# A change to a kernel

A Trainium2 kernel in Tile. Each change is traced through the code before it is run; then its result is given, and at the end why.

## The inputs

From the reference program:

~~~python
D_MODEL = 1024
BATCH = 1
SEQ = 1024
DEPTH = 2
N_MIXERS = 2
GRID_W = 64
EPS = 1e-6
ATT_HEADS = 8
ATT_KV_HEADS = 2
ATT_HEAD_DIM = 128
ATT_GROUP = ATT_HEADS // ATT_KV_HEADS
ATT_Q_BLOCK = 128
ROPE_THETA = 10000.0
ATT_Q_W = ATT_HEADS * ATT_HEAD_DIM
ATT_KV_W = ATT_KV_HEADS * ATT_HEAD_DIM
ATT_IN_W = 2 * ATT_Q_W + 2 * ATT_KV_W
GDN_QK_HEADS = 8
GDN_V_HEADS = 16
GDN_DK = 128
GDN_DV = 128
GDN_CONV = 5
GDN_CHUNK = 64
GDN_QK_W = GDN_QK_HEADS * GDN_DK
GDN_V_W = GDN_V_HEADS * GDN_DV
GDN_CONV_W = 2 * GDN_QK_W + GDN_V_W
GDN_IN_W = GDN_CONV_W + GDN_V_W + 4 * GDN_V_HEADS
D_FF = 2816
FFN_CONV = 3
kernel_name = "hybrid_axial_gqa_gated_deltanet_convffn_encoder"
_drawn_inputs = setup_inputs
def setup_inputs(seed: int = 0) -> dict:
    key = jax.random.key(seed)
    ks = jax.random.split(key, 24)
    n_attn = (DEPTH + N_MIXERS - 1) // N_MIXERS
    n_gdn = DEPTH // N_MIXERS
    f32 = jnp.float32
    def w(k, shape, fan_in):
        return jax.random.normal(k, shape, f32) * (fan_in ** -0.5)
    def gain(k, shape):
        return 1.0 + 0.02 * jax.random.normal(k, shape, f32)
    a_log = jnp.log(jax.random.uniform(ks[12], (n_gdn, 2, GDN_V_HEADS), f32, 1.0, 16.0))
    dt = jnp.exp(jax.random.uniform(ks[13], (n_gdn, 2, GDN_V_HEADS), f32,
                                    float(np.log(1e-3)), float(np.log(1e-1))))
    dt_bias = dt + jnp.log(-jnp.expm1(-dt))
    return {
        "x": jax.random.normal(ks[0], (BATCH, SEQ, D_MODEL), f32),
        "norm_mix": gain(ks[1], (DEPTH, D_MODEL)),
        "norm_ffn": gain(ks[2], (DEPTH, D_MODEL)),
        "norm_final": gain(ks[3], (D_MODEL,)),
        "attn_w_in": w(ks[4], (n_attn, D_MODEL, ATT_IN_W), D_MODEL),
        "attn_q_norm": gain(ks[5], (n_attn, ATT_HEAD_DIM)),
        "attn_k_norm": gain(ks[6], (n_attn, ATT_HEAD_DIM)),
        "attn_w_out": w(ks[7], (n_attn, ATT_Q_W, D_MODEL), ATT_Q_W),
        "gdn_w_in": w(ks[8], (n_gdn, D_MODEL, GDN_IN_W), D_MODEL),
        "gdn_conv_w": w(ks[9], (n_gdn, GDN_CONV, GDN_CONV_W), GDN_CONV),
        "gdn_conv_b": 0.02 * jax.random.normal(ks[10], (n_gdn, GDN_CONV_W), f32),
        "gdn_a_log": a_log,
        "gdn_dt_bias": dt_bias,
        "gdn_o_norm": gain(ks[14], (n_gdn, GDN_DV)),
        "gdn_w_out": w(ks[15], (n_gdn, GDN_V_W, D_MODEL), GDN_V_W),
        "ffn_w_up": w(ks[16], (DEPTH, D_MODEL, 2 * D_FF), D_MODEL),
        "ffn_conv_w": w(ks[17], (DEPTH, FFN_CONV, 2 * D_FF), FFN_CONV),
        "ffn_conv_b": 0.02 * jax.random.normal(ks[18], (DEPTH, 2 * D_FF), f32),
        "ffn_w_down": w(ks[19], (DEPTH, D_FF, D_MODEL), D_FF),
    }
def setup_inputs(seed=0):
    import zlib
    import numpy as np
    out = dict(_drawn_inputs(seed))
    spreads = {}
    factors = {'norm_mix': 3.372,
     'norm_final': 9.017,
     'attn_q_norm': 8.0,
     'attn_k_norm': 8.0,
     'gdn_conv_b': 3.17,
     'gdn_o_norm': 16.215,
     'norm_ffn': 4.991,
     'ffn_conv_b': 5.049}
    for name, (base, spread) in spreads.items():
        noise = np.random.default_rng([zlib.crc32(name.encode()), seed]).standard_normal(out[name].shape)
        drawn = base * np.exp(spread * noise) if base else spread * noise
        out[name] = __import__('jax').numpy.asarray(drawn.astype(out[name].dtype))
    for name, factor in factors.items():
        out[name] = (out[name] * factor).astype(out[name].dtype)
    return out
~~~

## The kernel

This version passes the check below. Parts that the changes do not touch are left out, as marked.

~~~python
from contextlib import ExitStack, contextmanager
from functools import partial
import numpy as np
import concourse.bass as bass
import concourse.tile as tile
from concourse import mybir
from concourse.bass_utils import run_bass_kernel_spmd
F32 = mybir.dt.float32
F32R = mybir.dt.float32r
F16 = mybir.dt.float16
AF = mybir.ActivationFunctionType
ALU = mybir.AluOpType
AX = mybir.AxisListType
PSUM = bass.MemoryType.PSUM
DRAM = bass.MemoryType.DRAM
P = 128
S = 1024
D = 1024
KT = D // P
NC = S // P
# ... lines 21 to 27 stand in the diff
HALVES = (slice(0, H2), slice(H2, S))
PARTS = (slice(0, H2), slice(H2, H2 + 2 * P), slice(H2 + 2 * P, S))
Q32 = [slice(32 * i, 32 * i + 32) for i in range(4)]
def flat(t):
    return t.rearrange("p a b -> p (a b)")
class Trunk:
    def __init__(self, ctx, tc, ap):
        self.tc, self.nc, self.ap = tc, tc.nc, ap
        nc = self.nc
        pool = lambda **k: ctx.enter_context(tc.tile_pool(reuse_waits="tile", **k))
        tc.cur_priority += 1000000
        self.const = pool(name="const", bufs=1)
        self.dram = pool(name="dram", bufs=1, space=DRAM)
        self.mm = pool(name="mm", bufs=2, space=PSUM)
        self.ring = "sp"
        self.wp = pool(name="wp", bufs=3)
        self.bp = pool(name="base", bufs=1)
        self.ones = self.const.tile([P, 1], F32, name="ones")
        nc.vector.memset(self.ones, 1.0)
        self.ident = self.load("ident", [P, P])
        self.power = self.const.tile([P, 16], F32, name="power")
        nc.vector.memset(self.power, -0.5)
        self.gain_mix = self.load("norm_mix", [P, 2, KT])
        self.gain_ffn = self.load("norm_ffn", [P, 2, KT])
        self.gain_final = self.load("norm_final", [P, KT])
    def load(self, name, shape, pool=None, src=None, bufs=None):
        t = (pool or self.const).tile(list(shape), F32, name=name, bufs=bufs)
        self.nc.sync.dma_start(out=t, in_=self.ap[name] if src is None else src)
        return t
    def base(self, i, dtype=F32R):
        return self.bp.tile([P, S], dtype, name=f"base{i}")
    def big(self):
        return self.mm.tile([P, S], F32, name="mm")
    def bank(self):
        return getattr(self, self.ring).tile([P, H2], F32, name=self.ring)
# ... lines 63 to 69 left out
    def banks(self, **bufs):
        ctx = ExitStack()
        for n, b in bufs.items():
            setattr(self, n, ctx.enter_context(self.tc.tile_pool(reuse_waits="tile", name=n, bufs=b, space=PSUM)))
        return ctx
    def spill(self, name, src, shape=(P, S)):
        t = self.dram.tile(list(shape), F32, name=name)
        self.nc.sync.dma_start(out=t, in_=src)
        return t
    def spill_h(self, name, parts=HALVES):
        t = [self.dram.tile([P, S], F32, name=f"{name}{k}") for k in range(KT)]
# ... lines 81 to 84 left out
    def split(self, src, hi, lo, engine=None):
        self.nc.scalar.copy(out=hi, in_=src)
        (engine or self.nc.vector).tensor_tensor(out=lo, in0=src, in1=hi.bitcast(F32), op=ALU.subtract)
    def weights(self, src, raws=None):
        kt, n = src.shape[1], src.shape[2]
        step = H2 // n
        out = []
        for k in range(0, kt, step):
            c = min(step, kt - k)
            raw = (raws or self.wp).tile([P, H2], F32, name="w_raw", bufs=RAWS if raws else 2)[:, :c * n]
            hi, lo = (t[:, :c * n] for t in self.pair(self.wp, "w", H2))
            self.nc.sync.dma_start(out=raw, in_=src[:, k:k + c].rearrange("p k n -> p (k n)"))
            self.split(raw, hi, lo)
            out += [(hi[:, i * n:(i + 1) * n], lo[:, i * n:(i + 1) * n]) for i in range(c)]
        return out
    def dense(self, acc, w, ys, halves=HALVES, first=True, last=True):
        n = len(ys)
        one = len(halves) == 1
        for k, ((hi, lo), (yh, yl)) in enumerate(zip(w, ys)):
            for t, (a, y) in enumerate(((hi, yh), (hi, yl), (lo, yh))):
                for hs in halves:
                    self.nc.tensor.matmul(acc if one else acc[:, hs], lhsT=a, rhs=y[:, hs],
                                          start=(first and k + t == 0), stop=(last and k == n - 1 and t == 2))
# ... lines 108 to 110 left out
    def pair(self, pool, tag="y", w=S):
        return (pool.tile([P, w], F32R, name=tag + "h"), pool.tile([P, w], F32R, name=tag + "l"))
# ... lines 113 to 129 left out
    def squares(self, x, cs, k):
        nc = self.nc
        if k == 0:
            nc.scalar.activation(out=self.ssq[:, cs], in_=x, func=AF.Square)
        else:
            sq = self.sqp.tile([P, H2], F32, name="sq", bufs=2)[:, :cs.stop - cs.start]
            nc.scalar.activation(out=sq, in_=x, func=AF.Square)
            nc.vector.tensor_tensor(out=self.ssq[:, cs], in0=self.ssq[:, cs], in1=sq, op=ALU.add)
# ... lines 138 to 145 left out
    def norm(self, h, gain, ys=None, out=None, between=None, tmp=None):
        nc = self.nc
        for i, hs in enumerate(HALVES):
            if i and between:
                between()
            with self.ahead(1 - i):
                if i and between:
                    accs = self.bank(), self.bank()
                else:
                    acc = self.big()
                    accs = [acc[:, b] for b in HALVES]
# ... lines 157 to 164 left out
    def rope(self, acc, gain, swap_gain, sq, tmp):
        nc = self.nc
        raw = tmp.tile([P, S], F32, name="t")
        sw = tmp.tile([P, S], F32, name="t")
        nc.scalar.copy(out=raw, in_=acc)
# ... lines 170 to 176 left out
    def attention(self):
        nc, tc, ap = self.nc, self.tc, self.ap
        w = ap["attn_in"]
        with ExitStack() as ctx, ExitStack() as right:
            kv = right.enter_context(tc.tile_pool(reuse_waits="tile", name="kv", bufs=1, side="right"))
            tmp = right.enter_context(tc.tile_pool(reuse_waits="tile", name="tmp", bufs=5, side="right"))
# ... lines 183 to 188 left out
            qd, gd = [], []
            with tc.tile_pool(reuse_waits="tile", name="yp", bufs=KT) as yp, tc.tile_pool(reuse_waits="tile", name="rp", bufs=1) as rp:
# ... lines 191 to 200 left out
                ys = [self.pair(yp) for _ in range(KT)]
# ... lines 202 to 211 left out
                def keys(j, r, sq):
# ... lines 213 to 216 left out
                    for i, hs in enumerate(HALVES):
                        bc = self.spread(rk[:, 4 * i:4 * i + 4])
                        nc.vector.tensor_tensor(out=r[:, hs], in0=r[:, hs], in1=bc, op=ALU.mult)
                    self.split(r, *kp)
                    ks.append(kp)
                def queries(h, acc):
                    sq = tmp.tile([P, S], F32, name="t")
                    r = self.rope(acc, gains[:, 0:1], gains[:, 1:2], sq, tmp)
                    tot = self.bank()
# ... lines 226 to 229 left out
                def gate(h, acc):
                    sg = tmp.tile([P, S], F32, name="t")
                    nc.scalar.activation(out=sg, in_=acc, func=AF.Sigmoid)
                    gd.append(self.spill(f"gd{h}", sg))
                for j in range(2):
                    self.half_dense(acc[j], w[NH + j], ys, 1)
                first = turned(0, acc[0])
                accs = [self.bank() for _ in range(4)]
                for k in range(0, KT, 2):
                    for (hi, lo), (yh, yl) in zip(self.weights(ap["attn_v"][:, k:k + 2]), ys[k:k + 2]):
                        for i in range(NC):
                            for n, (a, b) in enumerate(((yh, hi), (yl, hi), (yh, lo))):
                                nc.tensor.matmul(accs[i // 2][:, i % 2 * 256:(i % 2 + 1) * 256],
                                                 lhsT=a[:, i * P:(i + 1) * P], rhs=b, start=(yh is ys[0][0] and i % 2 + n == 0),
                                                 stop=(yh is ys[-1][0] and i % 2 == 1 and n == 2))
                for i in range(4):
                    self.split(accs[i], flat(vh[:, 2 * i:2 * i + 2]), flat(vl[:, 2 * i:2 * i + 2]))
                keys(*first)
                last = lambda: keys(*turned(1, acc[1]))
                for h in range(NH):
                    q = proj(h)
                    last()
                    last = partial(queries, h, q)
                acc = proj(NH + 2)
                last()
                heads = Heads(self, qd, gd, ks, vh, vl, scale, tmp)
                heads.first()
# ... lines 257 to 259 left out
            olo = ctx.enter_context(tc.tile_pool(reuse_waits="tile", name="olo", bufs=1))
            with tc.tile_pool(reuse_waits="tile", name="qp", bufs=2) as qp, tc.tile_pool(reuse_waits="tile", name="pt", bufs=4) as ptp:
                ys = heads.run(olo, qp, ptp)
            right.close()
            self.out_proj(lambda m: ap["attn_out"][m], ys, lambda m: ap["xT"][m])
    def out_proj(self, w, ys, res):
        self.open_operands()
        self.open_h()
        with self.tc.tile_pool(reuse_waits="tile", name="ot", bufs=2) as ot:
            for cs in PARTS:
                n = cs.stop - cs.start
                for m0 in (0, 4):
                    accs = [self.bank()[:, :n] for _ in range(4)]
                    for k0, k1 in ((0, 4), (4, KT)) if cs.start + m0 == 0 else ((0, KT),):
                        for m in range(m0, m0 + 4):
                            wm = self.weights(w(m)[:, k0:k1], ot)
                            self.dense(accs[m - m0], wm, ys[k0:k1], [cs], first=(k0 == 0), last=(k1 == KT))
                            if k1 == KT:
                                r = ot.tile([P, H2], F32, name="res")[:, :n]
                                self.nc.sync.dma_start(out=r, in_=res(m)[:, cs])
                                self.nc.vector.tensor_tensor(out=self.h[m][:, cs], in0=accs[m - m0], in1=r, op=ALU.add)
                                self.squares(self.h[m][:, cs], cs, m)
    def open_operands(self):
        self.ops = ExitStack()
# ... lines 284 to 319 stand in the diff
        w = self.weights(ap["gdn_ab"])
        for hs in HALVES:
            acc = self.bank()[:64]
            self.dense(acc, w, ys, [hs])
            nc.scalar.copy(out=rows[:, hs], in_=acc)
        acc = self.bank()
        for n in range(NC):
            nc.tensor.transpose(out=acc[:, n * 64:(n + 1) * 64], in_=rows[:, n * P:(n + 1) * P],
                                identity=self.ident[:64, :64])
        ab = acc.rearrange("p (n d a j v) -> p d a j n v", n=NC, d=2, a=2, v=2)
        heads = lambda t: t.rearrange("p (j n v) -> p j n v", j=8, n=NC)
        every = lambda t: t.rearrange("p (j v) -> p j v", v=2).unsqueeze(2).broadcast_to([P, 8, NC, 2])
        dtb = self.load("dtb", [P, 2, 16], dp, ap["gdn_dt"].partition_broadcast(P))
        alog = self.load("alog", [P, 2, 16], dp, ap["gdn_alog"].partition_broadcast(P))
        tri = dp.tile([P, 4, P], F32, name="pr", bufs=6)[:, :2]
        nc.sync.dma_start(out=tri, in_=ap["tri"])
# ... lines 336 to 339 left out
        for d in range(2):
            nc.vector.tensor_tensor(out=heads(x[:, 0, d]), in0=ab[:, d, 0], in1=every(dtb[:, d]), op=ALU.add)
# ... lines 342 to 344 left out
        t = [flat(work()) for _ in range(4)]
        nc.vector.scalar_tensor_tensor(out=t[0], in0=xf, scalar=-1.0, in1=xf, op0=ALU.mult, op1=ALU.max)
        nc.scalar.activation(out=t[0], in_=t[0], func=AF.Exp, scale=-1.0)
        nc.vector.tensor_scalar(out=t[1], in0=t[0], scalar1=1.0, scalar2=None, op0=ALU.add)
        nc.scalar.activation(out=t[2], in_=t[1], func=AF.Ln)
        nc.vector.tensor_scalar(out=t[3], in0=t[1], scalar1=-1.0, scalar2=None, op0=ALU.add)
        nc.vector.tensor_tensor(out=t[0], in0=t[0], in1=t[3], op=ALU.subtract)
        nc.vector.reciprocal(out=t[1], in_=t[1])
        nc.vector.tensor_tensor(out=t[0], in0=t[0], in1=t[1], op=ALU.mult)
        nc.vector.tensor_tensor(out=t[0], in0=t[0], in1=t[2], op=ALU.add)
        nc.vector.scalar_tensor_tensor(out=sp.rearrange("p a d m -> p (a d m)"), in0=xf, scalar=0.0, in1=t[0],
                                       op0=ALU.max, op1=ALU.add)
# ... lines 357 to 360 left out
        acc = self.bank()
# ... lines 362 to 370 left out
        nc.vector.scalar_tensor_tensor(out=flat(self.ebias), in0=sp[:, 1].rearrange("p d m -> p (d m)"),
                                       scalar=-1.0, in1=flat(gc), op0=ALU.mult, op1=ALU.subtract)
        nc.scalar.activation(out=flat(self.egl), in_=tot, func=AF.Exp)
        nc.vector.tensor_tensor(out=t[0][:, :2 * P], in0=tot, in1=flat(self.ebias), op=ALU.add)
        nc.scalar.activation(out=flat(self.yds), in_=t[0][:, :2 * P], func=AF.Exp)
        rows = self.bank()
# ... lines 377 to 379 left out
        nc.scalar.copy(out=flat(rs), in_=rows[:, :2 * P])
        self.grow = self.dram.tile([2, P, P], F32, name="grow")
# ... lines 382 to 392 left out
    def gdn_in(self, j, ys, tmp, dp, begun=None):
# ... lines 394 to 401 left out
        def put(i, t):
            nc.sync.dma_start(out=pk[:, :, i].rearrange("n p c -> p n c"), in_=t.rearrange("p (n c) -> p n c", n=NC))
# ... lines 404 to 461 left out
    def decay(self, j, d, kks, qks, dp):
        nc = self.nc
        ah, al, prs = {}, {}, {}
        for i in (range(4) if d == 0 else range(3, -1, -1)):
# ... lines 466 to 468 left out
            m0 = 16 * j + 4 * i
# ... lines 470 to 484 left out
    def delta_buffers(self, dp):
# ... lines 486 to 494 left out
        half = {}
        for n, w in (("mask4", P), ("id32", 32), ("ident", P)):
            t = self.load(n, [P, w], dp) if n != "ident" else self.ident
            half[n] = dp.tile([P, w], F16, name=n + "_16", bufs=1)
# ... lines 499 to 503 left out
    def inverse(self, d, ah, al, dp):
        nc = self.nc
        ax, bx, t0, w0 = (self.zb[n] for n in ("ax", "bx", "t0", "w0"))
        up = [(Q32[i], Q32[i + 1]) for i in (0, 2)]
# ... lines 508 to 554 left out
        acc = packed()
# ... lines 556 to 561 left out
        acc = packed()
# ... lines 563 to 569 left out
        for h in range(2):
            ms = range(8 * h, 8 * h + 8)
# ... lines 572 to 583 left out
        for h in (range(4) if d == 0 else range(3, -1, -1)):
            ms = range(4 * h, 4 * h + 4)
# ... lines 586 to 683 left out
    def gdn(self):
        nc, tc, ap = self.nc, self.tc, self.ap
        self.pk, self.rq, self.zd, self.od = [], [], {}, []
        with ExitStack() as left, ExitStack() as right:
# ... lines 688 to 691 left out
            yp = yps.enter_context(tc.tile_pool(reuse_waits="tile", name="yp", bufs=KT))
            ys = self.halved_rows(yp)
            xd = self.spill_h("xd")
# ... lines 695 to 700 left out
            dp = right.enter_context(tc.tile_pool(reuse_waits="tile", name="dp", bufs=1, side="right"))
            tmp = right.enter_context(tc.tile_pool(reuse_waits="tile", name="tmp", bufs=3, side="right"))
# ... lines 703 to 707 left out
            for j in range(8):
                if j < 7:
                    grams[j + 1] = self.gdn_in(j + 1, ys, tmp, dp)
                if j == 6:
                    yps.close()
                    oy, st = (left.enter_context(tc.tile_pool(reuse_waits="tile", name=n, bufs=b))
# ... lines 714 to 734 left out
            os = self.split_rows(self.od[8:], oy, HALVES, lambda: self.wp.tile([P, H2], F32, name="w_raw", bufs=2))
# ... lines 736 to 750 left out
    def open_h(self):
        self.hp = ExitStack()
        hp = self.hp.enter_context(self.tc.tile_pool(reuse_waits="tile", name="hp", bufs=1, side="right"))
        self.h = [hp.tile([P, S], F32, name=f"h{k}") for k in range(KT)]
        self.open_squares(hp)
    def run(self, out, start, stop):
        nc, tc = self.nc, self.tc
        self.psum = self.banks(sp=4)
        if start > 0:
            if start % 2:
                self.open_operands()
            self.open_h()
            for k in range(KT):
                nc.sync.dma_start(out=self.h[k], in_=self.ap["xT"][k])
                for i, hs in enumerate(HALVES):
                    self.squares(self.h[k][:, hs], hs, k)
        stages = [self.attention, lambda: self.ffn_layer(0), self.gdn, lambda: self.ffn_layer(1)]
        for f in stages[start:stop]:
            f()
        if stop == 5:
            self.norm(self.h, self.gain_final,
                      out=lambda k, i, y: nc.sync.dma_start(out=out[k][:, HALVES[i]], in_=y))
        else:
            for k in range(KT):
                nc.sync.dma_start(out=out[k], in_=self.h[k])
        self.hp.close()
        if stop % 2 and stop < 5:
            self.ops.close()
        self.psum.close()
class UpProjection:
    def __init__(self, trunk, layer, us, gp):
        self.t, self.nc, self.us, self.gp, self.b = trunk, trunk.nc, us, gp, trunk.b
        self.w = trunk.ap["ffn_up"][layer]
        for n, i in (("t4", 0), ("22", 4)):
            self.b[n] = [[t[:, hs] for hs in HALVES] for t in (trunk.base(i + k) for k in range(4))]
        self.b["t3"] = [trunk.pair(us, f"t3{k}", H2) for k in range(4)]
        self.cw = trunk.load("ffn_cw", [P, 2 * NFF, 4], us, trunk.ap["ffn_cw"][layer], bufs=1)
        self.started = []
    def src(self, f, r, k):
        return self.w[r * NFF + f][:, 4 * k:4 * k + 4]
    def tokens(self, gain):
        t, nc, h = self.t, self.nc, self.t.h
        n = [0]
        def engine():
            n[0] += 1
            return nc.vector if n[0] % 3 else nc.gpsimd
        def sub(x, z, out):
            engine().tensor_tensor(out=out, in0=x, in1=z, op=ALU.subtract)
        def put(name, k, xs, x):
            hi, lo = self.b[name][k]
            t.split(x, hi[:, xs], lo[:, xs], engine())
        with t.ahead(1):
            acc = t.big()
            bc = t.scales(HALVES[0], *(acc[:, b] for b in HALVES))
        for k in range(KT):
            x = h[k][:, HALVES[0]]
            t.scaled(x, x, gain[:, k:k + 1], bc)
            put("11" if k < 4 else "21", k % 4, slice(0, H2), x)
        ys = []
        for part, cs in enumerate(PARTS[1:]):
            xs = slice(cs.start - H2, cs.stop - H2)
            y = [[h[k][:, xs], h[k][:, cs]] for k in range(KT)]
            ys.append((xs, y))
            acc = t.bank() if part else t.big()
            with t.ahead(2):
                bc = t.scales(cs, acc[:, :2 * P], acc[:, H2 - 2 * P:H2] if part else acc[:, H2:H2 + 2 * P])
            if part == 1:
                with t.ahead(1):
                    self.start(2)
            for k in range(4):
                t.scaled(y[k][1], y[k][1], gain[:, k:k + 1], bc)
                sub(y[k][1], y[k][0], y[k][0])
                put("t1", k, xs, y[k][0])
            for k in range(4):
                t.scaled(y[k + 4][1], y[k + 4][1], gain[:, k + 4:k + 5], bc)
                sub(y[k + 4][1], y[k][0], y[k][0])
                put("t2", k, xs, y[k][0])
        for xs, y in ys:
            for k in range(4):
                sub(y[k + 4][1], y[k][1], y[k][1])
                put("t3", k, xs, y[k][1])
            for k in range(4):
                sub(y[k + 4][0], y[k][0], y[k + 4][0])
                put("t4", k, xs, y[k + 4][0])
                put("22", k, xs, y[k + 4][1])
    def start(self, n):
        for _ in range(n):
            p1, p25, ua = self.begin()
            for k, (acc, name) in enumerate(((p1, "11"), (p25[:, HALVES[0]], "21"))):
                self.t.dense(acc, self.t.weights(self.src(len(self.started), 0, k)), self.b[name], [slice(0, H2)])
            self.nc.scalar.copy(out=ua[:, HALVES[0]], in_=p1)
            self.started.append((p25, ua))
    def begin(self):
        return self.t.bank(), self.t.big(), self.us.tile([P, S], F32, name="ua", bufs=2)
    def operands(self, f):
# ... lines 846 to 852 stand in the diff
                x = slot(f"a{r}{k}")
                nc.sync.dma_start(out=x, in_=self.src(f, r, k).rearrange("p k n -> p (k n)"))
                raw.append(x)
        a11, a12, a21, a22 = raw
        s = [slot("s") for _ in range(4)]
        for i, (x, z, op, e) in enumerate(((a21, a22, ALU.add, nc.gpsimd), (s[0], a11, ALU.subtract, nc.vector),
                                           (a11, a21, ALU.subtract, nc.gpsimd), (a12, s[1], ALU.subtract, nc.vector))):
            e.tensor_tensor(out=s[i], in0=x, in1=z, op=op)
        return {"p1": (a11, "11"), "p2": (a12, "21"), "p5": (s[0], "t1"), "p6": (s[1], "t2"), "p7": (s[2], "t3"),
                "p4": (a22, "t4"), "p3": (s[3], "22")}
    def product(self, acc, ops, name):
        x, col = ops[name]
        hi, lo = self.t.pair(self.t.wp, "w", H2)
        self.t.split(x, hi, lo, self.nc.gpsimd if name in ("p6", "p4") else self.nc.vector)
# ... lines 867 to 873 stand in the diff
            nc.vector.tensor_tensor(out=out, in0=acc, in1=x, op=ALU.add)
        for f in range(NFF):
            early = f < len(self.started)
            with t.ahead(early):
                ops = self.operands(f)
            if early:
                p25, ua = self.started[f]
            else:
                p1, p25, ua = self.begin()
                nc.scalar.copy(out=ua[:, HALVES[0]], in_=self.product(p1, ops, "p1"))
                self.product(p25[:, HALVES[0]], ops, "p2")
            p2, p5 = (p25[:, hs] for hs in HALVES)
            ub = up.tile([P, S], F32, name="ub", bufs=2)
            u2 = self.us.tile([P, H2], F32, name="u2", bufs=1)
            (ua0, ua1), (ub0, ub1) = ([u[:, hs] for hs in HALVES] for u in (ua, ub))
            with t.ahead(early):
                self.product(p5, ops, "p5")
                p6 = self.product(t.bank(), ops, "p6")
            add(u2, ua0, p6)
            add(ua0, ua0, p2)
            add(ua1, u2, p5)
            add(ub1, u2, self.product(t.bank(), ops, "p7"))
            add(ub0, ub1, self.product(t.bank(), ops, "p4"))
# ... lines 897 to 904 stand in the diff
                nc.vector.scalar_tensor_tensor(out=c[:, :S - 1], in0=u[:, 1:], scalar=cw[:, i, 2:3],
                                               in1=c[:, :S - 1], op0=ALU.mult, op1=ALU.add)
# ... lines 907 to 936 stand in the diff
    def __getitem__(self, idx):
        i = idx[1].start // H2
        return self.tiles[i][:, idx[1].start - i * H2:idx[1].stop - i * H2]
class Heads:
    def __init__(self, trunk, qd, gd, ks, vh, vl, scale, tmp):
        self.t, self.nc = trunk, trunk.nc
        self.qd, self.gd, self.ks, self.vh, self.vl, self.scale, self.tmp = qd, gd, ks, vh, vl, scale, tmp
        self.groups = [(h, i) for h in range(NH) for i in range(2)]
        self.qs, self.sgs, self.ps, self.accs, self.waiting, self.ys = {}, {}, {0: []}, {}, [], []
    def queries(self, g, pair):
        h, half = self.groups[g]
        q = self.tmp.tile([P, S], F32, name="t")[:, :H2]
        self.nc.sync.dma_start(out=q, in_=self.qd[h][:, HALVES[half]])
        self.qs[g] = pair
        self.t.split(q, *pair)
    def gate(self, g):
        h, half = self.groups[g]
        self.sgs[g] = self.tmp.tile([P, H2], F32, name="sg", bufs=3)
        self.nc.sync.dma_start(out=self.sgs[g], in_=self.gd[h][:, HALVES[half]])
    def first(self):
        self.queries(0, [self.t.base(k)[:, :H2] for k in (2, 3)])
        for i in range(4):
            self.scores(0, self.t.base(4 + i, F32))
    def scores(self, g, p):
        nc = self.nc
        h, half = self.groups[g]
# ... lines 963 to 966 left out
        acc = self.t.big()
        tok = slice(i * P, (i + 1) * P)
        for n, (a, b) in enumerate(((qh, kh), (qh, kl), (ql, kh))):
            for s in HALVES:
                nc.tensor.matmul(acc[:, s], lhsT=a[:, tok], rhs=b[:, s], start=n == 0, stop=n == 2)
        i += 4 * half
# ... lines 973 to 980 left out
    def weigh(self):
        nc = self.nc
        g, j, (ph, pl) = self.waiting.pop(0)
        h, half = self.groups[g]
        if j == 0:
            self.accs[g] = self.t.bank()
        vc = slice(h // 4 * P, (h // 4 + 1) * P)
        for n, (a, b) in enumerate(((self.vh, ph), (self.vh, pl), (self.vl, ph))):
            nc.tensor.matmul(self.accs[g], lhsT=a[:, j, vc], rhs=b, start=(j + n == 0), stop=(j == NC - 1 and n == 2))
        if j == NC - 1:
            hs = HALVES[half]
            hi, lo = (y[:, hs] for y in self.ys[h])
            og = self.tmp.tile([P, S], F32, name="t")[:, :H2]
            nc.vector.tensor_tensor(out=og, in0=self.accs.pop(g), in1=self.sgs.pop(g), op=ALU.mult)
            self.t.split(og, hi, lo)
    def run(self, olo, qp, ptp):
        nc, t = self.nc, self.t
        self.ys = [(t.base(h), olo.tile([P, S], F32R, name=f"ol{h}")) for h in range(NH)]
        self.gate(0)
        for g, (h, half) in enumerate(self.groups):
            if g + 1 < len(self.groups):
                self.queries(g + 1, t.pair(qp, "q", H2))
                self.gate(g + 1)
            self.ps[g + 1] = []
            for j in range(NC):
                if g + 1 < len(self.groups) and j % 2 == 0:
                    self.scores(g + 1, qp.tile([P, S], F32, name="p", bufs=8))
                pt = t.bank()
                for i in range(4):
                    nc.tensor.transpose(out=pt[:, i * P:(i + 1) * P], in_=self.ps[g][i][:, j * P:(j + 1) * P],
                                        identity=t.ident)
                self.waiting.append((g, j, t.pair(ptp, "p", H2)))
                t.split(pt, *self.waiting[-1][2])
                if len(self.waiting) > LAG:
                    self.weigh()
            del self.ps[g]
        while self.waiting:
            self.weigh()
        return self.ys
def tiles(w, kt):
    k, n = w.shape
    return np.ascontiguousarray(w.reshape(k // P, P, n // P, P).transpose(2, 1, 0, 3))
def lanes(v):
    v = v.reshape(v.shape[:-1] + (-1, P))
    return np.ascontiguousarray(np.moveaxis(v, -1, 0))
def arrays(i):
    a = {}
    a["xT"] = np.ascontiguousarray(i["x"][0].T).reshape(KT, P, S)
    a["ident"] = np.eye(P, dtype=np.float32)
    a["norm_ffn"] = lanes(i["norm_ffn"])
# ... lines 1031 to 1037 stand in the diff
    a["attn_v"] = np.ascontiguousarray(w[:, 10 * P:12 * P].reshape(KT, P, 256).transpose(1, 0, 2))
    a["attn_out"] = tiles(i["attn_w_out"][0], KT)
    sw = np.arange(P).reshape(4, 32)[[1, 0, 3, 2]].reshape(-1)
    qg, kg = i["attn_q_norm"][0], i["attn_k_norm"][0]
    a["attn_gain"] = np.ascontiguousarray(np.stack([qg, qg[sw], kg, kg[sw]], 1))
    a["cos"], a["sin"] = rope_tables()
    a["norm_final"] = lanes(i["norm_final"])
    w = i["gdn_w_in"][0]
    a["gdn_in"] = tiles(w[:, :48 * P], KT)
    a["gdn_ab"] = np.ascontiguousarray(w[:, 48 * P:].reshape(KT, P, 64).transpose(1, 0, 2))
    a["gdn_out"] = tiles(i["gdn_w_out"][0], 16)
    cwb = np.concatenate([i["gdn_conv_w"][0], i["gdn_conv_b"]], 0)
    a["gdn_cw"] = np.ascontiguousarray(lanes(cwb).transpose(0, 2, 1))
    a["gdn_dt"] = i["gdn_dt_bias"][0]
    a["gdn_alog"] = i["gdn_a_log"][0]
    a["gdn_gain"] = i["gdn_o_norm"][0].reshape(P, 1)
    a.update(delta_constants())
    return a
def delta_constants():
    f = np.float32
    r = np.arange(P)
    le = r[:, None] <= r[None, :]
    a = {"tri": np.ascontiguousarray(np.stack([le, le.T], 1).astype(f))}
    a["maskneg"] = np.ascontiguousarray(np.where(np.stack([le, le.T], 1), 0.0, -1e30).astype(f))
    a["negoff"] = (np.eye(P) - 1).astype(f)
    a["mask4"] = (r[:, None] // 4 == r[None, :] // 4).astype(f)
    row, col = r[:, None] % 32, np.arange(32)[None, :]
# ... lines 1065 to 1069 left out
    lv = np.stack([np.stack([m(b) for b in (4, 8, 16)], 1) for m in (lower, upper)], 1)
    a["lvl"] = np.ascontiguousarray(lv.astype(f))
    return a
def rope_tables():
    f = np.float32
    inv = f(10000.0) ** (-(np.arange(32, dtype=f) * f(2.0) / f(64)))
    row = np.repeat(np.arange(16), 64).astype(f)
    col = np.tile(np.arange(64), 16).astype(f)
    ang = np.concatenate([inv[:, None] * row, inv[:, None] * col]).astype(f)
    c, s = np.cos(ang), np.sin(ang)
    cos = np.concatenate([c[:32], c[:32], c[32:], c[32:]])
    sin = np.concatenate([-s[:32], s[:32], -s[32:], s[32:]])
    return cos.astype(f), sin.astype(f)
def build(nc, arrs, start=0, stop=5):
    ap = {n: nc.dram_tensor(f"in_{n}_dram", v.shape, mybir.dt.from_np(v.dtype), kind="ExternalInput").ap()
          for n, v in arrs.items()}
    out = nc.dram_tensor("out_0_dram", (KT, P, S), F32, kind="ExternalOutput").ap()
    with tile.TileContext(nc) as tc, ExitStack() as ctx:
        Trunk(ctx, tc, ap).run(out, start, stop)
def kernel(**inputs):
    import concourse.bacc as bacc
    arrs = arrays({n: np.asarray(v) for n, v in inputs.items()})
# ... lines 1092 to 1095 left out
    return np.ascontiguousarray(got.reshape(D, S).T).reshape(1, S, D)
~~~

## The check

Each version is built for the chip and then run in the instruction-level simulator with its race detector on. The run must end, and the outputs must be finite and agree with the reference within bounds. A version can fail by a data race, a semaphore race, a deadlock, NaN or inf, wrong values, a read of memory that it has not written, or a refusal by the build. The simulator fills memory that was never written with NaN and refuses most reads of bytes that still belong to an earlier tile. Tile gives a tile its slot at its first write; tiles of one tag take their slots in the order in which the code first writes them, while other ready work may be reordered; a deadlock over slots is found when the kernel is built.

## Change 1, to the kernel above

~~~diff
--- before.py
+++ after.py
@@ -21,7 +21,8 @@
 NH = 8
 EPS = 1e-6
 NFF = 22
-G_FIRST, G_MORE = 6, 21
+NP = NFF // 2
+G_FIRST = 5
 LAG = 2
 RAWS = 7
 H2 = S // 2
@@ -284,36 +285,19 @@
         pool = self.ops.enter_context(self.tc.tile_pool(reuse_waits="tile", name="ops", bufs=1, side="right"))
         self.b = {n: [self.pair(pool, f"{n}{k}", H2) for k in range(4)] for n in ("11", "21", "t1", "t2")}
     def ffn_layer(self, layer):
-        nc, tc, ap = self.nc, self.tc, self.ap
-        gd = [self.dram.tile([P, S], F32, name=f"g{layer}_{f}") for f in range(NFF)]
+        tc = self.tc
         xd = self.spill_h(f"xf{layer}_", PARTS)
         with ExitStack() as ctx:
-            gs = GatedRows(self, gd, ctx)
+            down = DownProjection(self, layer, xd, ctx)
             with tc.tile_pool(reuse_waits="tile", name="us", bufs=1) as us:
-                up = UpProjection(self, layer, us, gs.gp)
+                up = UpProjection(self, layer, us, down.gp)
                 up.tokens(self.gain_ffn[:, layer])
                 self.hp.close()
                 with tc.tile_pool(reuse_waits="tile", name="up", bufs=2) as pool:
-                    up.run(pool, gs)
+                    up.run(pool, down)
             self.ops.close()
             self.open_h()
-            gs.more()
-            self.ffn_down(layer, gs, xd)
-    def ffn_down(self, layer, gs, xd):
-        nc, ap = self.nc, self.ap
-        for i, hs in enumerate(HALVES):
-            g = gs.half(i)
-            for m0 in (0, 4):
-                accs = [self.bank() for _ in range(4)]
-                for k0, k1 in (((0, 4), (4, 8), (8, 12), (12, 16), (16, NFF)) if m0 == 0 else ((0, NFF),)):
-                    for m in range(4):
-                        w = self.weights(ap["ffn_down"][layer, m0 + m][:, k0:k1])
-                        self.dense(accs[m], w, g[k0:k1], [slice(0, H2)], first=(k0 == 0), last=(k1 == NFF))
-                        if k1 == NFF:
-                            r = gs.raw()
-                            nc.sync.dma_start(out=r, in_=xd[m0 + m][:, hs])
-                            nc.vector.tensor_tensor(out=self.h[m0 + m][:, hs], in0=accs[m], in1=r, op=ALU.add)
-                            self.squares(self.h[m0 + m][:, hs], hs, m0 + m)
+            down.run()
     def gates(self, ys, dp, tmp):
         nc, ap = self.nc, self.ap
         rows = tmp.tile([P, S], F32, name="t")[:64]
@@ -846,7 +830,7 @@
         nc, raw = self.nc, []
         slot = lambda n: self.up.tile([P, H2], F32, name=n, bufs=2 if n[0] == "a" else 3)
         if f < 2:
-            free = iter([self.gp.tile([P, H2], F32, name=n) for n in 3 * ("gh", "gl")])
+            free = iter([self.gp.tile([P, H2], F32, name=n) for n in (3 - f) * ("gh", "gl")])
             slot = lambda n, up=slot: next(free, None) or up(n)
         for r in range(2):
             for k in range(2):
@@ -867,7 +851,7 @@
         w = [(hi[:, k * P:(k + 1) * P], lo[:, k * P:(k + 1) * P]) for k in range(4)]
         self.t.dense(acc, w, self.b[col], [slice(0, H2)])
         return acc
-    def run(self, up, gs):
+    def run(self, up, down):
         t, nc = self.t, self.nc
         self.up, cw = up, self.cw
         def add(out, x, acc):
@@ -897,8 +881,8 @@
             add(ub1, ub1, p5)
             add(ua1, ua1, self.product(t.bank(), ops, "p3"))
             ts = []
-            for u, i in ((ua, f), (ub, NFF + f)):
-                c = up.tile([P, S], F32, name="t", bufs=2)
+            for u, i, n in ((ua, f, 2), (ub, NFF + f, 1)):
+                c = up.tile([P, S], F32, name=f"t{n}", bufs=n)
                 nc.scalar.activation(out=c, in_=u, func=AF.Identity, scale=cw[:, i, 1:2], bias=cw[:, i, 3:4])
                 nc.vector.scalar_tensor_tensor(out=c[:, 1:], in0=u[:, :S - 1], scalar=cw[:, i, 0:1],
                                                in1=c[:, 1:], op0=ALU.mult, op1=ALU.add)
@@ -907,30 +891,128 @@
                 ts.append(c)
             nc.scalar.activation(out=ts[0], in_=ts[0], func=AF.Silu)
             nc.vector.tensor_tensor(out=ts[0], in0=ts[0], in1=ts[1], op=ALU.mult)
-            nc.sync.dma_start(out=gs.gd[f], in_=ts[0])
+            down.take(f, ts[0], up)
             if f == NFF - 4:
-                gs.prefetch()
-class GatedRows:
-    def __init__(self, trunk, gd, ctx):
-        self.t, self.gd, self.ctx = trunk, gd, ctx
-        self.gp = ctx.enter_context(trunk.tc.tile_pool(reuse_waits="tile", name="gp", bufs=G_FIRST))
-        self.rp = ctx.enter_context(trunk.tc.tile_pool(reuse_waits="tile", name="rp", bufs=2))
+                down.prefetch()
+class DownProjection:
+    def __init__(self, trunk, layer, xd, ctx):
+        self.t, self.nc, self.xd, self.ctx = trunk, trunk.nc, xd, ctx
+        self.w = trunk.ap["ffn_down"][layer]
+        self.gd = {n: [trunk.dram.tile([P, H2], F32, name=f"g{layer}_{n}_{p}") for p in range(NP)]
+                   for n in ("11", "21", "22", "t1", "t2", "t3", "t4")}
+        pool = lambda **k: ctx.enter_context(trunk.tc.tile_pool(reuse_waits="tile", **k))
+        self.gp = pool(name="gp", bufs=G_FIRST)
+        self.rp = pool(name="rp", bufs=2)
+    def take(self, f, g, pool):
+        nc = self.nc
+        put = lambda n, x: nc.sync.dma_start(out=self.gd[n][f // 2], in_=x)
+        sub = lambda out, x, z: nc.gpsimd.tensor_tensor(out=out, in0=x, in1=z, op=ALU.subtract)
+        g0, g1 = (g[:, hs] for hs in HALVES)
+        if f % 2 == 0:
+            put("11", g0)
+            self.even = g0, g1
+            return
+        b11, b12 = self.even
+        put("21", g0)
+        put("22", g1)
+        t3 = pool.tile([P, H2], F32, name="t3", bufs=1)
+        sub(b11, b12, b11)
+        put("t1", b11)
+        sub(t3, g1, b12)
+        put("t3", t3)
+        sub(b12, g1, b11)
+        put("t2", b12)
+        sub(g0, g0, b12)
+        put("t4", g0)
     def prefetch(self):
-        self.ready = [self.get(f, 0, self.gp) for f in range(G_FIRST)]
+        self.ready = [self.tokens("11", p) for p in range(G_FIRST)]
     def raw(self):
         return self.rp.tile([P, H2], F32, name="raw")
-    def get(self, f, i, pool):
+    def tokens(self, name, p, pair=None):
         r = self.raw()
-        self.t.nc.sync.dma_start(out=r, in_=self.gd[f][:, HALVES[i]])
-        p = self.t.pair(pool, "g", H2)
-        self.t.split(r, *p)
-        return p
-    def more(self):
-        self.gm = self.ctx.enter_context(self.t.tc.tile_pool(reuse_waits="tile", name="gm", bufs=G_MORE))
-    def half(self, i):
-        pools = [self.gp] * G_FIRST + [self.gm] * (NFF - G_FIRST)
-        out = self.ready if i == 0 else []
-        return out + [self.get(f, i, pools[f]) for f in range(len(out), NFF)]
+        self.nc.sync.dma_start(out=r, in_=self.gd[name][p])
+        pair = pair or self.t.pair(self.gp, "g", H2)
+        self.t.split(r, *pair)
+        return pair
+    def load(self, x, i, j, p):
+        self.nc.sync.dma_start(out=x, in_=self.w[(2 * p + j) * P:(2 * p + j + 1) * P, i * H2:(i + 1) * H2])
+        return x
+    def run(self):
+        t, nc = self.t, self.nc
+        gm = self.ctx.enter_context(t.tc.tile_pool(reuse_waits="tile", name="gm", bufs=1))
+        slot = lambda n, dtype=F32: [gm.tile([P, H2], dtype, name=f"{n}_{p}") for p in range(NP)]
+        base = [x[:, hs] for x in [t.base(i, F32) for i in range(8)] for hs in HALVES]
+        u, a12 = base[:4], base[4:4 + NP]
+        a11, a21, a22, s = (slot(n) for n in ("a11", "a21", "a22", "s"))
+        h = lambda m, i: t.h[m][:, HALVES[i]]
+        def weights(p, x, pair=None):
+            pair = pair or t.pair(t.wp, "w", H2)
+            t.split(x, *pair)
+            return pair
+        def product(name, x, ms=range(4), ys=None, keep=None):
+            acc = t.big()
+            accs = [acc[:, HALVES[0]], acc[:, HALVES[1]], t.bank(), t.bank()][:len(ms)]
+            for p in range(NP):
+                w = x(p)
+                y = ys(p) if ys else self.tokens(name, p)
+                for acc, m in zip(accs, ms):
+                    t.dense(acc, [[a[:, m * P:(m + 1) * P] for a in w]], [y], [slice(0, H2)],
+                            first=p == 0, last=p == NP - 1)
+            return list(zip(ms, accs))
+        def residual(m, i):
+            r = self.raw()
+            nc.sync.dma_start(out=r, in_=self.xd[m][:, HALVES[i]])
+            return r
+        def add(out, x, z, engine=nc.vector):
+            engine.tensor_tensor(out=out, in0=x, in1=z, op=ALU.add)
+        def sub(out, x, z, engine=nc.vector):
+            engine.tensor_tensor(out=out, in0=x, in1=z, op=ALU.subtract)
+            return out
+        def done(m, i, first):
+            t.squares(h(m, i), HALVES[i], 0 if first else 1)
+        def w1(p):
+            raw = t.wp.tile([P, H2], F32, name="w_raw", bufs=2)
+            return weights(p, self.load(raw, 0, 0, p))
+        for m, acc in product("11", w1, ys=lambda p: self.ready[p] if p < G_FIRST else self.tokens("11", p)):
+            nc.scalar.copy(out=u[m], in_=acc)
+            add(h(m, 0), acc, residual(m, 0))
+        for m, acc in product("21", lambda p: weights(p, self.load(a12[p], 0, 1, p))):
+            add(h(m, 0), acc, h(m, 0))
+            done(m, 0, m == 0)
+        def w5(p):
+            for j, a in enumerate((a21, a22)):
+                self.load(a[p], 1, j, p)
+            add(s[p], a21[p], a22[p], nc.gpsimd)
+            return weights(p, s[p])
+        for m, acc in product("t1", w5):
+            for k in (m, 4 + m):
+                add(h(k, 1), acc, residual(k, 1))
+        def w6(p):
+            self.load(a11[p], 0, 0, p)
+            sub(s[p], s[p], a11[p], nc.gpsimd)
+            return weights(p, s[p])
+        for m, acc in product("t2", w6):
+            add(u[m], acc, u[m])
+            add(h(m, 1), h(m, 1), u[m], nc.gpsimd)
+        for m, acc in product("t3", lambda p: weights(p, sub(a21[p], a11[p], a21[p], nc.gpsimd))):
+            add(u[m], acc, u[m])
+            add(h(4 + m, 1), h(4 + m, 1), u[m], nc.gpsimd)
+            done(4 + m, 1, m == 0)
+            r = residual(4 + m, 0)
+            add(h(4 + m, 0), r, u[m], nc.gpsimd)
+        for m, acc in product("t4", lambda p: weights(p, a22[p])):
+            add(h(4 + m, 0), acc, h(4 + m, 0))
+            done(4 + m, 0, False)
+        for p in range(NP):
+            sub(a12[p], a12[p], s[p], nc.gpsimd)
+        sides = [list(zip(*(slot(n, F32R) for n in names))) for names in (("a11", "a21"), ("s", "a22"))]
+        for p in range(NP):
+            weights(p, a12[p], sides[0][p])
+            self.tokens("22", p, sides[1][p])
+        for ms in ((0, 1, 2), (3,)):
+            for m, acc in product("22", lambda p: sides[0][p], ms, lambda p: sides[1][p]):
+                add(h(m, 1), acc, h(m, 1))
+                done(m, 1, False)
 class Halved:
     def __init__(self, *tiles):
         self.tiles = tiles
@@ -1031,7 +1113,7 @@
     cwb = np.concatenate([i["ffn_conv_w"], i["ffn_conv_b"][:, None]], 1)
     a["ffn_cw"] = np.ascontiguousarray(lanes(cwb).transpose(1, 0, 3, 2))
     a["ffn_up"] = np.stack([tiles(w, KT) for w in i["ffn_w_up"]])
-    a["ffn_down"] = np.stack([tiles(w, NFF) for w in i["ffn_w_down"]])
+    a["ffn_down"] = i["ffn_w_down"]
     a["norm_mix"] = lanes(i["norm_mix"])
     w = i["attn_w_in"][0]
     a["attn_in"] = tiles(np.concatenate([w[:, :10 * P], w[:, 12 * P:]], 1), KT)
~~~

### Trace

1. The diff, in order.
 - Constants: `NP = 11`, `G_FIRST = 5` (was 6), `G_MORE` removed.
 - `ffn_layer`: `DownProjection` replaces `GatedRows` and `ffn_down`. Tags touched: `gh`, `gl`, `raw`, and those of pool `gm`.
 - `operands`: `(3 - f)` pairs of borrowed `gp` tiles.
 - `UpProjection.run`: tag `t` becomes `t2` (2 slots) and `t1` (1 slot); `down.take` replaces one store.
 - `DownProjection`: 77 DRAM tiles [128, 512]; `take`, `tokens`, `load`, and `run` with `base0..7`, `gm`, both PSUM pools, `h` and `ssq`.
 - `arrays`: `ffn_down` is passed as [2, 2816, 1024].

2. Borrowed tiles. For f=0 the iterator holds 3 `gh` and 3 `gl`; for f=1, 2 and 2. That makes 5 of each against `bufs=G_FIRST` = 5, so no borrowed tile waits. `operands` asks for 8 slots and therefore uses all of them. Is f=1 short of `s` slots? It now takes s[0..3] from tag `s` with 3 slots, after f=0 took s[2], s[3]. s[1] and s[2] of f=1 wait for the p7 and p3 splits of f=0, and s[3] waits for the p5 split of f=1. That split needs only s[0] and a `w` pair. Both s[3] and the split's `lo` run on VectorE, yet the split is ready work and can go first. Every f from 2 on has this same need of four tiles on three slots, each resolved by its own p5 split. No cycle.

3. `take`. At f=0, `put("11", g0)` stores B11 and keeps both halves. At f=1: `sub(b11, b12, b11)` gives T1=B12-B11; `sub(t3, g1, b12)` gives T3=B22-B12; `sub(b12, g1, b11)` gives T2=B22-T1; `sub(g0, g0, b12)` gives B21-T2. Does an in-place write overtake a store? Each store and its overwriter touch one tile, so Tile puts the completion wait between them. In-place operands coincide element for element, and all are in SBUF, legal for GpSimd. The even tile must survive one more f: `t2` slots go 0 (f=0), 1 (f=1), 0 (f=2), and f=2 waits only for the stores of f=1. f=20 and 21 fill p=10. `t1` is free after the product `ts[0]*ts[1]`; `t3` after its store.

4. Space while `up` runs, in bytes per partition.
 - base 8·4096 = 32768
 - wp 6·2048 + 2·2048 = 16384
 - ops 32·2048 = 65536
 - gp 10·2048 = 20480
 - rp 4096
 - us 8·2048 + 704 + 2·4096 + 2048 = 27328
 - up: `a` 16384, `s` 6144, `ub` 8192, `t2` 8192, `t1` 4096, `t3` 2048 = 45056
 
 The sum is 211648. Visible constants are ones, ident 512, power 64, gains 64+64+32; rounded to 32 bytes, 768. The total is 212416 against about 212,800, leaving about 400. The old total was 2048 lower. It fits on the printed lines; a further constant in an omitted line could use up the margin, and that cannot be settled here.

5. Space in the down phase. `gm` has 4·11 tags of 2048 = 90112 and gp 20480, together 110592. Before: 42·2048 + 24576 = 110592. Equal.

6. Prefetch at f=18 reads `gd["11"][0..4]`, stored at f=0,2,4,6,8. It takes all five `gh`/`gl` slots, free since f=1. In `product("11")`, p=5 takes the slot of `ready[0]`, whose readers are the p=0 matmuls emitted before. `raw` cycles over two slots, each freed by its split or its add.

7. Weights. `load(x, i, j, p)` reads rows (2p+j)·128 and columns i·512, so partitions are the contraction rows and `a[:, m*P:(m+1)*P]` selects output block m of half i. For p=10, j=1 the rows end at 2816, in bounds. Each of the four arrays has 11 tiles; `base[4:15]` has 11 of the 16 halves, and `u` takes base[0..3] with no overlap. The new base tiles wait for the old operands `t4` and `22` to be released by their last matmuls.

8. Algebra. A11=(0,0), A12=(0,1), A21=(1,0), A22=(1,1). `w5` gives S1=A21+A22; `w6` gives S2=S1-A11; the `t3` product uses A11-A21; last, A12-S2.
 - h(m,0) = P1+res+P2.
 - h(m,1) = P5+res+(P1+P6)+P3.
 - h(4+m,1) = P5+res+(P1+P6+P7).
 - h(4+m,0) = res+(P1+P6+P7)+A22·(B21-T2).
 
 These are the Winograd identities, the last with the sign folded into T4. The order also holds: `u[m]` gains P6 before h(m,1) uses it, and P7 only afterwards. The reads of S2 in `sub(a12...)` follow `w6`'s final write.

9. PSUM. `product` takes one `mm` tile (two banks) and two `sp` tiles. The pools have 2 and 4 slots, so two products fit and a third waits for the adds of the first. `dense` starts at p=0, t=0 and stops at p=10, t=2, one group per bank, so no group's start clears another's bits. For `(0, 1, 2)` one bank tile is never written, and for `(3,)` two are. Do they take slots? A slot is given at the first write, so they do not. The unwritten half of the `mm` tile for `(3,)` is never read.

10. Collisions. In product 11 ScalarE reads `acc` in `nc.scalar.copy(out=u[m], in_=acc)` and VectorE reads it in `add(h(m, 0), acc, ...)`. The Trainium skill's PSUM page says that two reads of one bank collide as well. Both accesses go through one tile, so Tile's tracking per bank orders them, and m=0 against m=1 are different banks. All `add` calls with `acc` use the default VectorE with one PSUM input; each GpSimd call has SBUF operands only.

11. Retagging. `sides` makes F32R tiles under `a11_p`, `a21_p`, `s_p`, `a22_p`. Is an old one still needed? A11's last reader is the P7 subtraction, A21's the P7 split, A22's the P4 split, S2's the loop `sub(a12[p], a12[p], s[p])`, which ends before `sides` is built. The new tiles are fully written by `weights(...)` and `self.tokens("22", ...)` before `product` reads them. Both products over `22` reuse them, with columns up to 3·128+128 = 512. `split` rounds into F32R for both parts.

12. Squares. Half 0: h0 after P2 with k=0 opens `ssq`, then h1..3, then h4..7 after P4. Half 1: h4 after P7 opens it, then h5..7, then h0..3. Eight terms each, and each `done` follows the final add of its block. `open_h` runs before `down.run()`, so `h`, `ssq` and `sqp` exist. The residuals come from `xd`, spilled before `hp.close()`.

13. Weighing. No ordering or value fault follows from the printed lines. The riskiest new access is the retagged `s_p` slot, closed by the completed `sub(a12...)` loop and the release of the old tile. What stays open is the margin of about 400 bytes of step 4, and to a lesser degree the rounding of a second Winograd level, softened by the hi/lo split. The forecast is a pass, with a space refusal as the main alternative.

Verdict before the run: it passes the check (chance of passing: 80 in 100).

### Result

The version passed the check.

## Why change 1 passed

A near version deadlocked:

~~~text
DeadlockException: Deadlock detected!
Tile base2_9644 (needed by I-9978, InstDMACopy from kernel.py::938) is waiting for a slot of tag 'base2' (without tag= or offset=, a tile's tag is its name) of pool 'base' (bufs=1); all of that tag's slots are held by base2_9643.
Tile base3_9646 (needed by I-10024, InstDMACopy from kernel.py::938) is waiting for a slot of tag 'base3' (without tag= or offset=, a tile's tag is its name) of pool 'base' (bufs=1); all of that tag's slots are held by base3_9645.
[cut]
~~~

From that version to this one:

~~~diff
--- before.py
+++ after.py
@@ -942,5 +942,5 @@
         gm = self.ctx.enter_context(t.tc.tile_pool(reuse_waits="tile", name="gm", bufs=1))
         slot = lambda n, dtype=F32: [gm.tile([P, H2], dtype, name=f"{n}_{p}") for p in range(NP)]
-        base = [t.base(i, F32)[:, hs] for i in range(8) for hs in HALVES]
+        base = [x[:, hs] for x in [t.base(i, F32) for i in range(8)] for hs in HALVES]
         u, a12 = base[:4], base[4:4 + NP]
         a11, a21, a22, s = (slot(n) for n in ("a11", "a21", "a22", "s"))
~~~

The easiest place to break was the allocation of the sixteen half-width buffers. `base` makes a tile named `base{i}` in a pool with `bufs=1`, and `u` and `a12` keep views of those tiles across many products. The passing line builds the eight tiles once in `[t.base(i, F32) for i in range(8)]` and slices each one twice, so both halves share one tile and one slot.

The near version wrote `t.base(i, F32)[:, hs] for i in range(8) for hs in HALVES`. That calls `base` sixteen times, giving two tiles per tag on one slot. `base[4:4 + NP]` makes `a12[0]` and `a12[1]` the two tiles of `base2`, and `a12[2]` and `a12[3]` those of `base3`. In `product("21", ...)` the load of `a12[1]` needs the `base2` slot, yet `a12[0]` stays live until `sub(a12[p], a12[p], s[p], nc.gpsimd)` and the final weight split. Those come after products that depend on the blocked one. The message names `base2` and `base3`, each held by one tile and awaited by an `InstDMACopy`; likely these are the loads of `a12[1]` and `a12[3]`.

The deciding rule, one slot per tile of a tag up to `bufs`, comes from the code and the message.

On a chip. No chip run of this version is shown, and a pass in the simulator leaves that open.

The trace in hindsight. The forecast was right. No step examined what decided it: step 7 counted "`base[4:15]` has 11 of the 16 halves" and found no overlap, which is true, but did not ask how many tiles each `base{i}` tag receives. Step 13 then named `s_p` as the riskiest access.

Step 3 has one false statement: "f=2 waits only for the stores of f=1". Slot 0 also waits for `sub(g0, g0, b12)`, which reads `b12` after its last store is issued; no cycle follows. The sums of steps 4 and 5 recount to 212416 and 110592.

Step 4 left a doubt over constants in omitted lines, and step 13 one over rounding; the pass settles both for this check.

To carry over. When a change keeps slices of single-buffered tiles alive over a long phase, count the allocation calls per tag in the comprehension, not only the slices. A call repeated for each half creates a second tile that waits on the first one's slot.
